# A change to a kernel

A Trainium2 kernel in Tile. Each change is traced through the code before it is run; then its result is given, and at the end why.

## The inputs

From the reference program:

~~~python
D_MODEL = 1024
BATCH = 1
SEQ = 256
DEPTH = 2
D_MIX = D_MODEL
D_A = D_MIX // 4
H_A = 4
HD_A = D_A // H_A
CHUNK = 128
D_B = D_MIX // 2
H_B = 4
DH_B = D_B // (2 * H_B)
D_C = D_MIX // 4
G_C = 4
GD_C = D_C // G_C
POOL_WINDOWS = (2, 4, 8, 16)
D_IN = 2 * D_A + 3 * D_B + D_C
Q_BLOCK = 128
NUM_BUCKETS = 32
MAX_EXACT = NUM_BUCKETS // 2
MAX_DISTANCE = 128
D_FF = 2816
N_EXPERTS = 8
TOP_K = 2
D_FF_EXPERT = 3584
N_DENSE = (DEPTH + 1) // 2
N_MOE = DEPTH // 2
ALPHA = (2 * DEPTH) ** 0.25
BETA = (8 * DEPTH) ** -0.25
EPS = 1e-5
kernel_name = "hybrid_gmlp_diffattn_pool_moe_deepnorm"
F32 = jnp.float32
_drawn_inputs = setup_inputs
def setup_inputs(seed: int = 0) -> dict:
    key = jax.random.key(seed)
    ks = jax.random.split(key, 24)
    nrm = lambda k, shape, sc: jax.random.normal(k, shape, F32) * sc
    return {
        "x": nrm(ks[0], (BATCH, SEQ, D_MODEL), 1.0),
        "w_in": nrm(ks[1], (DEPTH, D_MODEL, D_IN), D_MODEL ** -0.5),
        "w_out": nrm(ks[2], (DEPTH, D_MIX, D_MODEL), BETA * D_MIX ** -0.5),
        "gmlp_ws": nrm(ks[3], (DEPTH, H_A, CHUNK, CHUNK), CHUNK ** -0.5),
        "gmlp_bs": 1.0 + nrm(ks[4], (DEPTH, H_A, CHUNK), 0.02),
        "lam_q1": nrm(ks[5], (DEPTH, DH_B), 0.1),
        "lam_k1": nrm(ks[6], (DEPTH, DH_B), 0.1),
        "lam_q2": nrm(ks[7], (DEPTH, DH_B), 0.1),
        "lam_k2": nrm(ks[8], (DEPTH, DH_B), 0.1),
        "diff_subln_g": 1.0 + nrm(ks[9], (DEPTH, 2 * DH_B), 0.02),
        "rel_bias": nrm(ks[10], (NUM_BUCKETS, H_B), 0.5),
        "pool_w": nrm(ks[11], (DEPTH, G_C, GD_C, GD_C), GD_C ** -0.5),
        "pool_scale": 1.0 + nrm(ks[12], (DEPTH, D_C), 0.1),
        "ln1_g": 1.0 + nrm(ks[13], (DEPTH, D_MODEL), 0.02),
        "ln1_b": nrm(ks[14], (DEPTH, D_MODEL), 0.02),
        "ln2_g": 1.0 + nrm(ks[15], (DEPTH, D_MODEL), 0.02),
        "ln2_b": nrm(ks[16], (DEPTH, D_MODEL), 0.02),
        "ffn_w1": nrm(ks[17], (N_DENSE, D_MODEL, D_FF), D_MODEL ** -0.5),
        "ffn_w3": nrm(ks[18], (N_DENSE, D_MODEL, D_FF), D_MODEL ** -0.5),
        "ffn_w2": nrm(ks[19], (N_DENSE, D_FF, D_MODEL), BETA * D_FF ** -0.5),
        "router_w": nrm(ks[20], (N_MOE, D_MODEL, N_EXPERTS), D_MODEL ** -0.5),
        "moe_w1": nrm(ks[21], (N_MOE, N_EXPERTS, D_MODEL, D_FF_EXPERT), D_MODEL ** -0.5),
        "moe_w3": nrm(ks[22], (N_MOE, N_EXPERTS, D_MODEL, D_FF_EXPERT), D_MODEL ** -0.5),
        "moe_w2": nrm(ks[23], (N_MOE, N_EXPERTS, D_FF_EXPERT, D_MODEL), BETA * D_FF_EXPERT ** -0.5),
    }
def setup_inputs(seed=0):
    import zlib
    import numpy as np
    out = dict(_drawn_inputs(seed))
    spreads = {}
    factors = {'gmlp_bs': 26.165, 'lam_q1': 2.706, 'diff_subln_g': 7.128, 'pool_scale': 3.912}
    for name, (base, spread) in spreads.items():
        noise = np.random.default_rng([zlib.crc32(name.encode()), seed]).standard_normal(out[name].shape)
        drawn = base * np.exp(spread * noise) if base else spread * noise
        out[name] = __import__('jax').numpy.asarray(drawn.astype(out[name].dtype))
    for name, factor in factors.items():
        out[name] = (out[name] * factor).astype(out[name].dtype)
    return out
~~~

## The kernel

This version passes the check below. Parts that the changes do not touch are left out, as marked.

~~~python
import math
from contextlib import ExitStack
import numpy as np
import concourse.bass as bass
import concourse.tile as tile
from concourse import mybir
from concourse._compat import with_exitstack
from concourse.masks import make_identity
F32 = mybir.dt.float32
F32R = mybir.dt.float32r
I32 = mybir.dt.int32
AF = mybir.ActivationFunctionType
ALU = mybir.AluOpType
AX = mybir.AxisListType
ENG = mybir.EngineType
P = 128
D = 1024
S = 256
KC = D // P
DEPTH = 2
H = 4
D_FF = 2816
NE = 8
FE = 3584
ALPHA = (2 * DEPTH) ** 0.25
EPS = 1e-5
NEG = -1.0e30
WINDOWS = (2, 4, 8, 16)
UW = 1024
# ... lines 30 to 33 left out
def trunk_kernel(ctx: ExitStack, tc: tile.TileContext, x, w_in, w_out, gmlp_ws, gmlp_bs, lam_q1, lam_k1,
                 lam_q2, lam_k2, diff_subln_g, rel_bias, pool_w, pool_scale, ln1_g, ln1_b, ln2_g, ln2_b,
                 ffn_w1, ffn_w3, ffn_w2, router_w, moe_w1, moe_w3, moe_w2, k_misc, k_band, k_hot, out):
    nc = tc.nc
    V, A, G, T = nc.vector, nc.scalar, nc.gpsimd, nc.tensor
    raws = ctx.enter_context(tc.tile_pool(name="raws", bufs=RAW))
    splits = ctx.enter_context(tc.tile_pool(name="splits", bufs=HL))
    keep = ctx.enter_context(tc.tile_pool(name="keep", bufs=1))
    small = ctx.enter_context(tc.tile_pool(name="small", bufs=4))
    dram = ctx.enter_context(tc.tile_pool(name="dram", bufs=1, space=bass.MemoryType.DRAM))
    ps = ctx.enter_context(tc.tile_pool(name="ps", bufs=4, space=bass.MemoryType.PSUM))
    def rot(name="rot"):
        return ps.tile([P, 512], F32, tag="rot", name=name)
    def acc(name="acc"):
        return ps.tile([P, 512], F32, tag="acc", name=name)
    def w2k(name, dt=F32):
        return work[0].tile([P, 512], dt, tag="w2k", name=name)
    def f32(ap):
        return ap.bitcast(F32)
    units = []
    def add_k(w, k0, nk, c0, nco):
# ... lines 55 to 62 stand in the diff
                w1, w3, w2, f0, nf = blk
                for w in (w1, w3):
                    add_k(w, 0, KC, f0, nf)
# ... lines 66 to 72 stand in the diff
            add_k(w_in[l], 0, 8, c0, 256)
        for r in W_OUT_ROWS:
            add_k(w_out[l], r, 2, 0, D)
        add_ffn(ffn_blocks if l % 2 == 0 else moe_blocks)
    state = {"load": 0, "split": 0, "use": 0, "done": 0}
    raw_t, hl_t = {}, {}
    def pump_loads(limit=RAW):
        while state["load"] < len(units) and state["load"] - state["split"] < limit:
            u = state["load"]
            src, a = units[u]
            t = raws.tile([P, UW], F32, tag="raw", name=f"raw{u}")
# ... lines 84 to 86 left out
    def pump(limit=HL):
        pump_loads()
        while state["split"] < len(units) and state["split"] - state["done"] < limit:
            u = state["split"]
            t = raw_t.pop(u)
            hi = splits.tile([P, UW], F32R, tag="hi", name=f"hi{u}")
            lo = splits.tile([P, UW], F32R, tag="lo", name=f"lo{u}")
            A.activation(hi, t, AF.Copy)
            (G if POOL and u % POOL == POOL - 1 else V).tensor_tensor(lo, t, f32(hi), op=ALU.subtract)
            hl_t[u] = (hi, lo)
            state["split"] += 1
            pump_loads()
    def take(n):
        got = []
        for _ in range(n):
            u = state["use"]
            state["use"] += 1
            a = units[u][1]
            got.append(tuple(t.rearrange("p (a b) -> p a b", a=a) for t in hl_t.pop(u)))
        return got
    def done(n):
        state["done"] += n
        pump()
    def passes(us, xh, xl, cols=slice(None)):
        pairs, k0 = [], 0
        for wh, wl in us:
            ks = range(wh.shape[1])
            pairs += [(x_(k0 + k), wh[:, k, cols]) for k in ks for x_ in (xh, xl)]
            pairs += [(xh(k0 + k), wl[:, k, cols]) for k in ks]
            k0 += len(ks)
        return pairs
    def mm(o, pairs, start=True, stop=True):
        for i, (st, mv) in enumerate(pairs):
            T.matmul(o, st, mv, start=start and i == 0, stop=stop and i == len(pairs) - 1)
    def split_to(hi, lo, src):
        A.activation(hi, src, AF.Copy)
        V.tensor_tensor(lo, src, f32(hi), op=ALU.subtract)
    xcur = keep.tile([P, 2, D], F32, name="xcur")
    for tb in range(2):
# ... lines 126 to 142 left out
    prep = pre.enter_context(tc.tile_pool(name="prep", bufs=1))
# ... lines 144 to 157 left out
    band = prep.tile([P, 4, 384], F32, name="band")
    nc.sync.dma_start(out=band, in_=k_band)
    wpool = prep.tile([P, DEPTH, 2, P], F32, name="wpool")
# ... lines 161 to 165 left out
    def bcast(v):
        ts = []
        for i in range(2):
            t = w2k("lnp")
            nc.gpsimd.dma_start(out=t, in_=bass.AP(tensor=v.tensor, offset=v.offset + 512 * i, ap=[[0, P], [1, 512]]))
            ts.append(t)
        return ts
    def xt_tiles(name):
        return (keep.tile([P, KC, S], F32R, tag="xTh", name=name + "h"),
                keep.tile([P, KC, S], F32R, tag="xTl", name=name + "l"))
    def transpose_x(dst, tb, c0, c1, plain=None):
        for c in range(c0, c1, 4):
            pt = rot("pxT")
            for k in range(4):
                T.transpose(pt[:, k * P:(k + 1) * P], xcur[:, tb, (c + k) * P:(c + k + 1) * P], ident)
            v = pt.rearrange("p (k t) -> p k t", k=4)
            sl = slice(tb * P, (tb + 1) * P)
            if plain is not None:
                A.activation(plain[:, c:c + 4, :], v, AF.Copy)
            if dst is not None:
                split_to(dst[0][:, c:c + 4, sl], dst[1][:, c:c + 4, sl], v)
    xT = xt_tiles("xT0")
    transpose_x(xT, 0, 0, 8)
    pump(1)
    transpose_x(xT, 1, 0, 8)
    pump()
    colT = prep.tile([P, 14], F32, name="colT")
    tbias = prep.tile([P, H, 384], F32, name="tbias")
    def parameters():
        pc = rot("pcols")
        T.transpose(pc[:, 0:14], cols, ident[0:14, 0:14])
        V.tensor_copy(colT, pc[:, 0:14])
        rbb = w2k("rbb")[0:33, :].rearrange("p (h t) -> p h t", h=H)
        V.tensor_copy(rbb, rb[:, :, None].to_broadcast([33, H, P]))
        scratch = dram.tile([H, P, 384], F32, name="scratch")
        for h in range(H):
            pr = rot("pR")
            T.matmul(pr[:, 0:384], rbb[:, h, :], hot, start=True, stop=True)
            rr = w2k("rr")
            A.activation(rr[:, 0:384], pr[:, 0:384], AF.Copy)
            nc.gpsimd.dma_start(out=scratch[h], in_=rr[:, 0:384])
            sc = scratch[h]
# ... lines 208 to 227 stand in the diff
            us = take(2)
            pq = rot("p" + nm)
            for hh in range(2):
                mm(pq[:, hh * S:(hh + 1) * S],
                   [(w, d) for d, w in passes(us, lambda k: xh[:, k, :], lambda k: xl[:, k, :],
                                              slice(hh * P, (hh + 1) * P))])
            t = w2k(nm)
            A.activation(t, pq, AF.Copy)
            qkv[nm] = t.rearrange("p (h t) -> p h t", h=2)
            done(2)
# ... lines 238 to 244 stand in the diff
            pS = [acc("pS") for _ in range(2)]
            e = prep.tile([P, 2, 384], F32, tag="e", name="e", bufs=4)
            for qb in range(2):
                nk = P * (qb + 1)
                for m in range(2):
                    sl = slice(m * 64, (m + 1) * 64)
                    T.matmul(pS[m][:, qb * P:qb * P + nk], q[sl, h % 2, qb * P:(qb + 1) * P], k[sl, h % 2, 0:nk],
# ... lines 252 to 280 stand in the diff
                for kb in range(qb + 1):
                    i = qb + kb
                    T.matmul(po[:, h * P:(h + 1) * P], aT[h][:, i * P:(i + 1) * P],
                             vt[h // 2][:, kb * 256 + (h % 2) * P:kb * 256 + (h % 2) * P + P],
# ... lines 285 to 292 stand in the diff
            V.tensor_reduce(ms, sq.rearrange("p (h d) -> p h d", h=H), axis=AX.X, op=ALU.add)
            G.tensor_scalar(ms, ms, 1.0 / P, EPS, op0=ALU.mult, op1=ALU.add)
            G.tensor_tensor(ms, ms, mhalf[:, 0:H], op=ALU.pow)
            V.tensor_tensor(ov, ov, ms[:, :, None].to_broadcast([P, H, P]), op=ALU.mult)
            pt = acc("poT")
            for h in range(H):
                T.transpose(pt[:, h * P:(h + 1) * P], o[:, h * P:(h + 1) * P], ident)
            for q in range(2):
                hi, lo = mix[1 + q]
                pv = pt[:, q * S:(q + 1) * S].rearrange("p (h t) -> p h t", h=2)
                ts = slice(qb * P, (qb + 1) * P)
                A.activation(hi[:, :, ts], pv, AF.Copy, scale=gl)
                V.scalar_tensor_tensor(lo[:, :, ts], pv, gl, f32(hi)[:, :, ts], op0=ALU.mult, op1=ALU.subtract)
# ... lines 306 to 330 stand in the diff
        junk = w2k("junk")[:, 0:64]
        for i in range(2):
            V.scalar_tensor_tensor(junk, lamv[:, 2 * i, l], 1.0, lamv[:, 2 * i + 1, l], op0=ALU.mult, op1=ALU.mult,
                                   accum_out=ssum[:, i:i + 1])
        nlam = small.tile([P, 1], F32, tag="nlam", name="nlam")
        A.activation(ssum, ssum, AF.Exp)
        V.scalar_tensor_tensor(nlam, ssum[:, 1:2], -lami, ssum[:, 0:1], op0=ALU.add, op1=ALU.subtract)
        gl = small.tile([P, 1], F32, tag="gl", name="gl")
        V.tensor_scalar(gl, colT[:, 8 + l:9 + l], 1.0 - lami, None, op0=ALU.mult)
        wsT = prep.tile([P, H, P], F32, tag="wsT", name="wsT")
        wm = ws_l[:, l]
        G.affine_select(out=wm, in_=wm, pattern=[[0, H], [-1, P]], compare_op=ALU.is_ge, fill=0.0, base=0,
                        channel_multiplier=1)
        unit_T("q0")
        pw = acc("pw")
# ... lines 346 to 381 stand in the diff
        v8 = v.rearrange("p (a d) -> p a d", d=64)
        sv = small.tile([P, 8], F32, tag="sv", name="sv")
        V.tensor_reduce(sv, v8, axis=AX.X, op=ALU.add)
        V.tensor_scalar(sv, sv, -1.0 / 64, None, op0=ALU.mult)
        V.tensor_tensor(v8, v8, sv[:, :, None].to_broadcast([P, 8, 64]), op=ALU.add)
        sq = w2k("sqv")
        A.activation(sq, v, AF.Square)
        V.tensor_reduce(sv, sq.rearrange("p (a d) -> p a d", d=64), axis=AX.X, op=ALU.add)
# ... lines 390 to 409 stand in the diff
            T.matmul(pg[:, h * P:(h + 1) * P].rearrange("p (a d) -> p a d", a=2), wsT[:, h, :],
                     v3[:, :, h * 64:(h + 1) * 64], start=True, stop=True)
        ya = w2k("ya")
        for h in range(H):
            V.scalar_tensor_tensor(ya.rearrange("p (a c) -> p a c", a=2)[:, :, h * 64:(h + 1) * 64],
                                   pg[:, h * P:(h + 1) * P].rearrange("p (a d) -> p a d", a=2),
# ... lines 416 to 460 stand in the diff
        pt = rot("pgT")
        for c in range(nf // P):
            T.transpose(pt[:, c * P:(c + 1) * P], g[:, c * P:(c + 1) * P], ident)
        gh, gl_ = w2k("gTh", F32R), w2k("gTl", F32R)
        split_to(gh[:, 0:nf], gl_[:, 0:nf], pt[:, 0:nf])
        return gh, gl_
    def y_mm(accs, gh, gl_, us, first, last):
# ... lines 468 to 474 stand in the diff
        tsl = [slice(tb * P, (tb + 1) * P) for tb in range(2)]
        gs = {}
        for j in range(n):
            nf = ffn_blocks[j][4]
            nu = nf // P
            if j == 0:
                w1, w3 = take(nu), take(nu)
                gs[j] = []
                for tb in range(2):
                    p1, p3 = rot("h1"), rot("h3")
# ... lines 485 to 496 stand in the diff
            for tb in range(2):
                p1 = rot("h1")
                h_mm(p1, xh, xl, tsl[tb], w1, nf)
                s = w2k("s")
                A.activation(s[:, 0:nf], p1[:, 0:nf], AF.Silu)
                ss.append(s)
            done(nu)
            gT = [turn_g(gs[j - 1][tb], ffn_blocks[j - 1][4]) for tb in range(2)]
            w3 = take(nu)
            for tb in range(2):
                p3 = rot("h3")
                h_mm(p3, xh, xl, tsl[tb], w3, nf)
                V.tensor_tensor(ss[tb][:, 0:nf], ss[tb][:, 0:nf], p3[:, 0:nf], op=ALU.mult)
            gs[j] = ss
            done(nu)
            w2 = take(ffn_blocks[j - 1][4] // P)
            if j < n - 1:
                for tb in range(2):
                    y_mm(accs[tb], *gT[tb], w2, j == 1, False)
                done(len(w2))
            else:
# ... lines 518 to 556 stand in the diff
    counts = moe.tile([P, NE], I32, name="counts")
# ... lines 558 to 564 stand in the diff
        V.tensor_copy(lg, pl[:, tb * NE:(tb + 1) * NE])
        lj = lg[:, None, :].to_broadcast([P, NE, NE])
        le = lg[:, :, None].to_broadcast([P, NE, NE])
        c1 = w2k("c1")[:, 0:64].rearrange("p (a b) -> p a b", a=NE)
        c2 = w2k("c2")[:, 0:64].rearrange("p (a b) -> p a b", a=NE)
        V.tensor_tensor(c1, lj, le, op=ALU.is_gt)
        V.tensor_tensor(c2, lj, le, op=ALU.is_equal)
        V.tensor_tensor(c2, c2, tri8, op=ALU.mult)
        V.tensor_tensor(c1, c1, c2, op=ALU.add)
        rank = small.tile([P, NE], F32, tag="rank", name="rank")
        V.tensor_reduce(rank, c1, axis=AX.X, op=ALU.add)
        V.tensor_scalar(sel[:, tb], rank, 2.0, None, op0=ALU.is_lt)
        mx = small.tile([P, 1], F32, tag="mxr", name="mxr")
        V.tensor_reduce(mx, lg, axis=AX.X, op=ALU.max, negate=True)
        A.activation(lg, lg, AF.Exp, bias=mx)
        sm = small.tile([P, 1], F32, tag="smr", name="smr")
        V.scalar_tensor_tensor(lg, lg, 1.0, sel[:, tb], op0=ALU.mult, op1=ALU.mult, accum_out=sm)
        V.reciprocal(sm, sm)
        V.tensor_scalar(gates[:, tb], lg, sm, None, op0=ALU.mult)
    pk = rot("pslot")
    T.matmul(pk[:, 0:NE], upper, sel[:, 0], start=True, stop=True)
    T.matmul(pk[:, NE:2 * NE], ones, sel[:, 0], start=True, stop=False)
    T.matmul(pk[:, NE:2 * NE], upper, sel[:, 1], start=False, stop=True)
    T.matmul(pk[:, 2 * NE:3 * NE], ones, sel[:, 0], start=True, stop=False)
    T.matmul(pk[:, 2 * NE:3 * NE], ones, sel[:, 1], start=False, stop=True)
    V.tensor_copy(counts, pk[:, 2 * NE:3 * NE])
    few = moe.tile([P, 2, NE], F32, name="few")
    V.tensor_scalar(few[:, 0], pk[:, 2 * NE:3 * NE], 64.5, None, op0=ALU.is_lt)
# ... lines 593 to 598 stand in the diff
    warm = small.tile([P, 1], F32, tag="warm", name="warm")
    A.activation(warm, gates[:, 1, 0:1], AF.Silu)
    xgs = [[moe.tile([P, KC, P], F32R, tag=f"xg{q}{i}", name=f"xg{q}{i}") for i in range(4)] for q in range(2)]
    gs = [[moe.tile([P, 512], F32, tag=f"g{q}{i}", name=f"g{q}{i}") for i in range(2)] for q in range(2)]
    hB = [moe.tile([P, 512], F32, tag=f"hB{i}", name=f"hB{i}") for i in range(2)]
    gT = [moe.tile([P, 512], F32R, tag=f"gT{i}", name=f"gT{i}") for i in range(4)]
    yacc = [[acc("py") for _ in range(2)] for _ in range(2)]
    for t in xgs[0] + xgs[1]:
        G.memset(f32(t)[:, 0, 0:1], 0.0)
    for t in gs[0] + gs[1] + hB:
        G.memset(t[:, 0:1], 0.0)
    for t in gT:
        G.memset(f32(t)[:, 0:1], 0.0)
# ... lines 612 to 614 left out
    cnt = [nc.values_load(counts[0:1, e:e + 1], engines=[ENG.PE, ENG.Activation, ENG.DVE], min_val=0, max_val=S,
                          skip_runtime_bounds_check_because=why) for e in range(NE)]
    def evac_gather(xg, i0, phi, plo, c, narrow):
        a, b_ = phi.rearrange("p (k t) -> p k t", k=4), plo.rearrange("p (k t) -> p k t", k=4)
        if narrow:
            A.activation(xg[i0][:, c:c + 4, 0:64], a[:, :, 0:64], AF.Copy)
            A.activation(xg[i0][:, c:c + 4, 64:128], b_[:, :, 64:128], AF.Copy)
        else:
            A.activation(xg[i0][:, c:c + 4, :], a, AF.Copy)
            A.activation(xg[i0 + 1][:, c:c + 4, :], b_, AF.Copy)
    def gather_sel(e):
        iot = w2k("iot")[:, 0:S]
        for b_ in range(2):
            sl = slice(b_ * P, (b_ + 1) * P)
            V.scalar_tensor_tensor(iot[:, sl], fold[:, sl], few[:, b_, e:e + 1], iota[:, sl], op0=ALU.mult, op1=ALU.add)
        se = moe.tile([P, 2, S], F32R, tag="se", name="se")
        for tb in range(2):
            V.tensor_scalar(se[:, tb], iot, slot[:, tb, e:e + 1], None, op0=ALU.is_equal)
        st = moe.tile([P, 2, S], F32R, tag="ste", name="ste", bufs=2)
# ... lines 634 to 639 left out
    def gather(e, se, c):
        xg = xgs[e % 2]
        def block(b_, narrow):
            pair = []
            for i in range(2):
                pgt = rot("pxg")
                for k in range(4):
                    for tb in range(2):
                        T.matmul(pgt[:, k * P:(k + 1) * P], x1[i][:, tb, (c + k) * P:(c + k + 1) * P],
                                 se[:, tb, b_ * P:(b_ + 1) * P], start=(tb == 0), stop=(tb == 1))
                pair.append(pgt)
            evac_gather(xg, 2 * b_, *pair, c, narrow)
        by_count(cnt[e], block)
    def evac_y(accs):
        yh = [w2k("yh", F32R) for _ in range(2)]
        yl = [w2k("yl", F32R) for _ in range(2)]
        for hf in range(2):
            split_to(yh[hf], yl[hf], accs[hf])
        return yh, yl
    def scatter(e, sb, y, st):
        yh, yl = y
        for tb in range(2):
            for hf in range(2):
                po = rot("psc")
                T.matmul(po, st[:, sb, tb * P:(tb + 1) * P], yh[hf], start=True, stop=False)
                T.matmul(po, st[:, sb, tb * P:(tb + 1) * P], yl[hf], start=False, stop=True)
                xs = xcur[:, tb, hf * 512:(hf + 1) * 512]
                V.scalar_tensor_tensor(xs, po, gates[:, tb, e:e + 1], xs, op0=ALU.mult, op1=ALU.add)
# ... lines 668 to 670 left out
        with cond.Else():
            block(0, False)
            with tc.If(n > P):
                with tc.If(n <= 192) as c2:
                    block(1, True)
                with c2.Else():
                    block(1, False)
    nb = FE // 512
    n = NE * nb
    every = slice(0, P)
# ... lines 681 to 686 stand in the diff
        pt = rot("pgT")
        if narrow:
            for k, h in enumerate((g, hB[b_])):
                for c in range(4):
                    T.matmul(pt[:, k * 256 + c * 64:k * 256 + (c + 1) * 64], h[:, c * P:(c + 1) * P], pairs,
                             start=True, stop=True)
            t = w2k("t")[:, 0:256]
            A.activation(t, pt[:, 0:256], AF.Silu)
            V.tensor_tensor(t, t, pt[:, 256:512], op=ALU.mult)
            tv = t.rearrange("p (c t) -> p c t", c=4)
            h3 = hi.rearrange("p (c t) -> p c t", c=4)
            V.tensor_copy(h3[:, :, 0:64], tv)
            V.tensor_tensor(h3[:, :, 64:128], tv, f32(hi).rearrange("p (c t) -> p c t", c=4)[:, :, 0:64], op=ALU.subtract)
        else:
            for c in range(4):
                T.transpose(pt[:, c * P:(c + 1) * P], g[:, c * P:(c + 1) * P], ident)
            split_to(hi, lo, pt)
    def h_block(xg, b_, narrow, us, name):
        ph = rot(name)
        if narrow:
            x0 = xg[2 * b_]
            mm(ph, [(x0[:, 2 * i + k, :], w[:, k, :]) for i in range(4) for w in us[i] for k in range(2)])
        else:
            h_mm(ph, xg[2 * b_], xg[2 * b_ + 1], every, us, 512)
        return ph
    def y_block(accs, j, b_, narrow, us, first, last):
        hi, lo = gT[2 * b_], gT[2 * b_ + 1]
        if narrow:
            for hf in range(2):
                mm(accs[hf], [(hi[:, i * P:(i + 1) * P], w[:, 0, hf * 512:(hf + 1) * 512]) for i in range(4) for w in us[i]],
                   first, last)
        else:
            y_mm(accs, hi, lo, us, first, last)
    ctx.enter_context(tc.manual_schedule())
    y_e = None
    for j in range(n + 1):
        e, i = divmod(j, nb)
        pe, pi = divmod(j - 1, nb)
        if j < n:
            xg = xgs[e % 2]
            us = take(4)
            def h1(b_, narrow):
                ph = h_block(xg, b_, narrow, us, "h1")
# ... lines 730 to 735 left out
            done(4)
        if j < n:
            us = take(4)
            def h3(b_, narrow):
                ph = h_block(xg, b_, narrow, us, "h3")
                if narrow:
                    A.activation(hB[b_], ph, AF.Copy)
                else:
                    d = gs[j % 2][b_]
                    V.tensor_tensor(d, d, ph, op=ALU.mult)
            by_count(cnt[e], h3)
            done(4)
        if j:
            us = take(4)
# ... lines 750 to 757 left out
            by_count(cnt[e], lambda b_, narrow: turn_block(j, b_, narrow))
        if e + 1 < NE:
            if i == 2:
                sel_e[e + 1] = gather_sel(e + 1)
            elif i in (3, 4):
                gather(e + 1, sel_e[e + 1][0], 4 * (i - 3))
        if j:
            done(4)
    scatter(NE - 1, 0, y_e, sel_e[NE - 1][1])
    with tc.If(cnt[NE - 1] > P):
# ... lines 768 to 775 stand in the diff
    misc[:, 0:128] = r[:, None] < r[None, :]
    misc[:, 128:384] = np.arange(256)[None, :]
    misc[:, 384:640] = -64.0 * ((np.arange(256) // 64) % 2)[None, :]
    e = np.arange(NE)
    misc[:, 640:704] = (e[None, :] < e[:, None]).astype(np.float32).reshape(1, 64)
    misc[:, 704:768] = (r[:, None] % 64) == np.arange(64)[None, :]
    band = np.zeros((P, 4, 384), np.float32)
    s, t = np.arange(P)[:, None], np.arange(256)[None, :]
    for g, w in enumerate(WINDOWS):
        cnt = np.minimum(t + 1, w).astype(np.float32)
        inside = (t >= s) & (t - s < w)
        band[:, g, 0:256] = inside * (np.float32(1) / cnt) - (s == t)
        t2 = t[:, 0:128]
        inside = (t2 >= s) & (t2 - s < w)
        band[:, g, 256:384] = inside * np.float32(1.0 / w) - (s == t2)
    dist = 255 - np.arange(384)
    nn = np.maximum(dist, 0)
    nf = np.maximum(nn, 1).astype(np.float32)
    large = 16 + (np.log(nf / np.float32(16)) / np.float32(math.log(128 / 16)) * np.float32(16)).astype(np.int32)
# ... lines 795 to 801 left out
    return {"k_misc": misc, "k_band": band, "k_hot": hot}
_INS = ["x", "w_in", "w_out", "gmlp_ws", "gmlp_bs", "lam_q1", "lam_k1", "lam_q2", "lam_k2", "diff_subln_g", "rel_bias",
        "pool_w", "pool_scale", "ln1_g", "ln1_b", "ln2_g", "ln2_b", "ffn_w1", "ffn_w3", "ffn_w2", "router_w",
        "moe_w1", "moe_w3", "moe_w2"]
_OUTS = [((1, S, D), "float32")]
def kernel(**inputs):
# ... lines 808 to 813 left out
    for name, v in data.items():
        a = np.ascontiguousarray(v)
        arrays[f"in_{name}_dram"] = a
        args.append(nc.dram_tensor(f"in_{name}_dram", a.shape, mybir.dt.from_np(a.dtype), kind="ExternalInput").ap())
    for i, (shape, dtype) in enumerate(_OUTS):
        dt = mybir.dt.from_np(np.dtype(dtype))
        args.append(nc.dram_tensor(f"out_{i}_dram", shape, dt, kind="ExternalOutput").ap())
# ... lines 821 to 824 left out
~~~

## The check

Each version is built for the chip and then run in the instruction-level simulator with its race detector on. The run must end, and the outputs must be finite and agree with the reference within bounds. A version can fail by a data race, a semaphore race, a deadlock, NaN or inf, wrong values, a read of memory that it has not written, or a refusal by the build. The simulator fills memory that was never written with NaN and refuses most reads of bytes that still belong to an earlier tile. Tile gives a tile its slot at its first write; tiles of one tag take their slots in the order in which the code first writes them, while other ready work may be reordered; a deadlock over slots is found when the kernel is built.

## Change 1, to the kernel above

~~~diff
--- before.py
+++ after.py
@@ -55,8 +55,8 @@
         step = UW // nco
         for k in range(k0, k0 + nk, step):
             units.append((w[k * P:(k + step) * P, c0:c0 + nco].rearrange("(c p) f -> p c f", p=P), step))
-    W_IN_COLS = [2048, 1536, 512, 1024, 768, 1280, 256, 0, 1792]
-    W_OUT_ROWS = [6, 0, 2, 4]
+    W_IN_COLS = [1536, 1792, 512, 1024, 768, 1280, 256, 0, 2048]
+    W_OUT_ROWS = [2, 4, 0, 6]
     def add_ffn(blocks):
         for j, blk in enumerate(blocks + [None]):
             if blk is not None:
@@ -66,7 +66,7 @@
             if j:
                 w1, w3, w2, f0, nf = blocks[j - 1]
                 add_k(w2, f0 // P, nf // P, 0, D)
-    ffn_blocks = [(ffn_w1[0], ffn_w3[0], ffn_w2[0], f0, nf) for f0, nf in [(0, 256)] + [(f, 512) for f in range(256, D_FF, 512)]]
+    ffn_blocks = [(ffn_w1[0], ffn_w3[0], ffn_w2[0], f0, nf) for f0, nf in [(0, 512), (512, 512), (1024, 256), (1280, 512), (1792, 512), (2304, 512)]]
     moe_blocks = [(moe_w1[0, e], moe_w3[0, e], moe_w2[0, e], f0, 512) for e in range(NE) for f0 in range(0, FE, 512)]
     for l in range(DEPTH):
         for c0 in W_IN_COLS:
@@ -208,20 +208,33 @@
             for o, c0, c1 in ((255, 0, 128), (127, 128, 384)):
                 nc.gpsimd.dma_start(out=tbias[:, h, c0:c1],
                                     in_=bass.AP(tensor=sc.tensor, offset=sc.offset + o, ap=[[383, P], [1, c1 - c0]]))
-    def layer_norm(tb, g, b):
-        st = small.tile([P, 2, 6], F32, tag="st", name="st")
-        for i in range(2):
-            V.bn_stats(st[:, i, :], xcur[:, tb, i * 512:(i + 1) * 512])
-        mv = small.tile([P, 2], F32, tag="mv", name="mv")
-        V.bn_aggr(mv, st)
+    def residual(tb, hf, acc_, sums):
+        xs = xcur[:, tb, hf * 512:(hf + 1) * 512]
+        V.scalar_tensor_tensor(xs, xs, ALPHA, acc_, op0=ALU.mult, op1=ALU.add, accum_out=sums[:, hf:hf + 1])
+    def layer_norm(tb, sums, g, b, after_half=None):
+        nmu = small.tile([P, 2], F32, tag="nmu", name="nmu")
+        V.tensor_scalar(nmu[:, 1:2], sums[:, 0:1], sums[:, 1:2], -1.0 / (32 * D), op0=ALU.add, op1=ALU.mult)
+        V.tensor_scalar(nmu[:, 0:1], sums[:, 0:1], sums[:, 1:2], -1.0 / D, op0=ALU.add, op1=ALU.mult)
+        sq = small.tile([P, 2], F32, tag="sq", name="sq")
         rs = small.tile([P, 1], F32, tag="rs", name="rs")
-        G.tensor_scalar(rs, mv[:, 1:2], EPS, None, op0=ALU.add)
+        halves = [xcur[:, tb, i * 512:(i + 1) * 512] for i in range(2)]
+        for i, v in enumerate(halves):
+            junk = w2k("junk")
+            A.activation(junk, v, AF.Square, bias=nmu[:, 1:2], scale=1.0 / 32, accum_out=sq[:, i:i + 1])
+        for i, v in enumerate(halves):
+            V.scalar_tensor_tensor(v, v, nmu[:, 0:1], g[i], op0=ALU.add, op1=ALU.mult)
+        G.tensor_scalar(rs, sq[:, 0:1], sq[:, 1:2], EPS, op0=ALU.add, op1=ALU.add)
         G.tensor_tensor(rs, rs, mhalf[:, 0:1], op=ALU.pow)
-        for i in range(2):
-            v = xcur[:, tb, i * 512:(i + 1) * 512]
-            V.scalar_tensor_tensor(v, v, mv[:, 0:1], g[i], op0=ALU.subtract, op1=ALU.mult)
+        for i, v in enumerate(halves):
             V.scalar_tensor_tensor(v, v, rs, b[i], op0=ALU.mult, op1=ALU.add)
-    def mixer(l, xT, after_block):
+            if after_half:
+                after_half(i)
+    def add_norm(tb, accs, g, b):
+        sums = small.tile([P, 2], F32, tag="sums", name="sums")
+        for hf in range(2):
+            residual(tb, hf, accs[hf], sums)
+        layer_norm(tb, sums, g, b)
+    def mixer(l, xT, after_block, turn_0, g, b):
         xh, xl = xT
         qkv = {}
         def unit_T(nm):
@@ -238,7 +251,7 @@
         def unit_N(pv, us, tb):
             sl = slice(tb * P, (tb + 1) * P)
             mm(pv[:, tb * 256:(tb + 1) * 256], passes(us, lambda k: xh[:, k, sl], lambda k: xl[:, k, sl]))
-        r1 = [small.tile([P, H], F32, tag="r1", name="r1") for _ in range(2)]
+        rc = small.tile([P, H, 2, 2], F32, tag="rc", name="rc")
         aT = {}
         def soft(h):
             q, k = qkv[f"q{h // 2}"], qkv[f"k{h // 2}"]
@@ -252,29 +265,29 @@
                              start=True, stop=True)
             for m in range(2):
                 V.scalar_tensor_tensor(e[:, m, :], pS[m][:, 0:384], 0.125, tbias[:, h, :], op0=ALU.mult, op1=ALU.add)
+            evs = [e[:, :, 0:P], e[:, :, P:3 * P]]
+            mx = small.tile([P, 2, 2], F32, tag="mx", name="mx")
+            sm = small.tile([P, 2, 2], F32, tag="sm", name="sm")
             for qb in range(2):
-                nk = P * (qb + 1)
-                ev = e[:, :, qb * P:qb * P + nk]
-                mx = small.tile([P, 2], F32, tag="mx", name="mx")
-                V.tensor_reduce(mx, ev, axis=AX.X, op=ALU.max, negate=True)
-                sm = small.tile([P, 2], F32, tag="sm", name="sm")
+                V.tensor_reduce(mx[:, qb], evs[qb], axis=AX.X, op=ALU.max, negate=True)
                 for m in range(2):
-                    A.activation(ev[:, m, :], ev[:, m, :], AF.Exp, bias=mx[:, m:m + 1], accum_out=sm[:, m:m + 1])
-                rc = small.tile([P, 2], F32, tag="rc", name="rc")
-                V.reciprocal(rc, sm)
-                V.tensor_copy(r1[qb][:, h:h + 1], rc[:, 0:1])
-                cf = small.tile([P, 1], F32, tag="cf", name="cf")
-                V.scalar_tensor_tensor(cf, sm[:, 0:1], nlam, rc[:, 1:2], op0=ALU.mult, op1=ALU.mult)
-                V.scalar_tensor_tensor(ev[:, 0, :], ev[:, 1, :], cf, ev[:, 0, :], op0=ALU.mult, op1=ALU.add)
+                    A.activation(evs[qb][:, m, :], evs[qb][:, m, :], AF.Exp, bias=mx[:, qb, m:m + 1],
+                                 accum_out=sm[:, qb, m:m + 1])
+            V.reciprocal(rc[:, h], sm)
+            cf = small.tile([P, 2], F32, tag="cf", name="cf")
+            V.scalar_tensor_tensor(cf, sm[:, :, 0], nlam, rc[:, h, :, 1], op0=ALU.mult, op1=ALU.mult)
+            for qb in range(2):
+                ev = evs[qb]
+                V.scalar_tensor_tensor(ev[:, 0, :], ev[:, 1, :], cf[:, qb:qb + 1], ev[:, 0, :],
+                                       op0=ALU.mult, op1=ALU.add)
             aT[h] = e
         def turn(h):
             pa = acc("pa")
             for i in range(3):
                 T.transpose(pa[:, i * P:(i + 1) * P], aT[h][:, 0, i * P:(i + 1) * P], ident)
             t = w2k("aT")
-            V.tensor_copy(t[:, 0:384], pa[:, 0:384])
+            A.activation(t[:, 0:384], pa[:, 0:384], AF.Copy)
             aT[h] = t
-        o_n = []
         def attend(qb):
             po = acc("po")
             for h in range(H):
@@ -285,8 +298,8 @@
                              start=(kb == 0), stop=(kb == qb))
             o = w2k("o")
             ov = o.rearrange("p (h d) -> p h d", h=H)
-            V.tensor_tensor(ov, po.rearrange("p (h d) -> p h d", h=H), r1[qb][:, :, None].to_broadcast([P, H, P]),
-                            op=ALU.mult)
+            V.tensor_tensor(ov, po.rearrange("p (h d) -> p h d", h=H),
+                            rc[:, :, qb, 0][:, :, None].to_broadcast([P, H, P]), op=ALU.mult)
             sq = w2k("sq")
             A.activation(sq, o, AF.Square)
             ms = small.tile([P, H], F32, tag="ms", name="ms")
@@ -306,25 +319,22 @@
         def mix_pair():
             return [w2k("mix", F32R).rearrange("p (c t) -> p c t", c=2) for _ in range(2)]
         mix = [None] * 4
-        wc, wv0 = take(2), take(2)
-        pcc, pv = rot("pcc"), rot("pV0")
+        wv = [take(2) for _ in range(2)]
+        pvs = [rot("pV") for _ in range(2)]
         if l == 0:
-            for tb in range(2):
-                unit_N(pcc, wc, tb)
-            for tb in range(2):
-                unit_N(pv, wv0, tb)
+            for q in range(2):
+                for tb in range(2):
+                    unit_N(pvs[q], wv[q], tb)
+            parameters()
         else:
             for tb in range(2):
-                unit_N(pcc, wc, tb)
-                unit_N(pv, wv0, tb)
+                for q in range(2):
+                    unit_N(pvs[q], wv[q], tb)
                 if tb == 0:
                     after_block()
-        if l == 0:
-            parameters()
-        ct, v0 = w2k("ct"), w2k("V0")
-        A.activation(ct, pcc, AF.Copy)
-        A.activation(v0, pv, AF.Copy)
-        vt = [v0]
+        vt = [w2k("V") for _ in range(2)]
+        for q in range(2):
+            A.activation(vt[q], pvs[q], AF.Copy)
         done(4)
         lami = 0.8 - 0.6 * math.exp(-0.3 * l)
         ssum = small.tile([P, 2], F32, tag="lsum", name="lsum")
@@ -346,36 +356,19 @@
         for h in range(H):
             T.transpose(pw[:, h * P:(h + 1) * P], wm[:, h, :], ident)
         A.activation(wsT, pw.rearrange("p (h t) -> p h t", h=H), AF.Copy)
-        pp = acc("pp")
-        for g in range(4):
-            o = (g % 2) * 64
-            q = g // 2
-            T.matmul(pp[o:o + 64, q * S:(q + 1) * S], ct[:, g * 64:(g + 1) * 64], band[:, g, 0:256],
-                     start=True, stop=False)
-            T.matmul(pp[o:o + 64, q * S + P:(q + 1) * S], ct[:, 256 + g * 64:256 + (g + 1) * 64], band[:, g, 256:384],
-                     start=False, stop=True)
-        yc = w2k("yc")
-        A.activation(yc, pp, AF.Copy)
         unit_T("k0")
-        pz = acc("pz")
-        for q in range(2):
-            T.matmul(pz[:, q * S:(q + 1) * S], wpool[:, l, q, :], yc[:, q * S:(q + 1) * S], start=True, stop=True)
-        mix[3] = mix_pair()
-        for q in range(2):
-            scl = colT[:, 10 + 2 * l + q:11 + 2 * l + q]
-            hi, lo = mix[3]
-            A.activation(hi[:, q, :], pz[:, q * S:(q + 1) * S], AF.Copy, scale=scl)
-            V.scalar_tensor_tensor(lo[:, q, :], pz[:, q * S:(q + 1) * S], scl, f32(hi)[:, q, :],
-                                   op0=ALU.mult, op1=ALU.subtract)
+        soft(0)
         unit_T("q1")
-        soft(0)
+        soft(1)
         unit_T("k1")
-        soft(1)
+        soft(2)
         pv = rot("pv")
         w = take(2)
         unit_N(pv, w, 0)
         turn(0)
+        soft(3)
         unit_N(pv, w, 1)
+        turn(1)
         v = w2k("v")
         A.activation(v, pv, AF.Gelu)
         done(2)
@@ -390,20 +383,25 @@
         G.tensor_scalar(sv, sv, 1.0 / 64, EPS, op0=ALU.mult, op1=ALU.add)
         G.tensor_tensor(sv, sv, mhalf, op=ALU.pow)
         V.tensor_tensor(v8, v8, sv[:, :, None].to_broadcast([P, 8, 64]), op=ALU.mult)
-        soft(2)
         pu = rot("pu")
         w = take(2)
         unit_N(pu, w, 0)
-        turn(1)
+        turn(2)
+        turn(3)
+        mix[1], mix[2] = mix_pair(), mix_pair()
+        attend(0)
         unit_N(pu, w, 1)
         u = w2k("u")
         A.activation(u, pu, AF.Gelu)
         done(2)
-        soft(3)
-        pv = rot("pV1")
+        attend(1)
+        pcc = rot("pcc")
         w = take(2)
-        unit_N(pv, w, 0)
-        turn(2)
+        unit_N(pcc, w, 0)
+        unit_N(pcc, w, 1)
+        ct = w2k("ct")
+        A.activation(ct, pcc, AF.Copy)
+        done(2)
         v3 = v.rearrange("p (a c) -> p a c", a=2)
         pg = acc("pg")
         for h in range(H):
@@ -416,45 +414,54 @@
                                    colT[:, l * H + h:l * H + h + 1],
                                    u.rearrange("p (a c) -> p a c", a=2)[:, :, h * 64:(h + 1) * 64],
                                    op0=ALU.add, op1=ALU.mult)
-        unit_N(pv, w, 1)
-        v1 = w2k("V1")
-        A.activation(v1, pv, AF.Copy)
-        vt.append(v1)
+        ws = [take(2) for _ in range(3)]
+        accs = [[rot("ph") for _ in range(2)] for _ in range(2)]
+        def out_rows(tb, i):
+            hi, lo = mix[W_OUT_ROWS[i] // 2]
+            sl = slice(tb * P, (tb + 1) * P)
+            for hf in range(2):
+                mm(accs[tb][hf], passes(ws[i], lambda k: hi[:, k, sl], lambda k: lo[:, k, sl],
+                                        slice(hf * 512, (hf + 1) * 512)), i == 0, i == 3)
+        out_rows(0, 0)
+        pp = acc("pp")
+        for gr in range(4):
+            o = (gr % 2) * 64
+            q = gr // 2
+            T.matmul(pp[o:o + 64, q * S:(q + 1) * S], ct[:, gr * 64:(gr + 1) * 64], band[:, gr, 0:256],
+                     start=True, stop=False)
+            T.matmul(pp[o:o + 64, q * S + P:(q + 1) * S], ct[:, 256 + gr * 64:256 + (gr + 1) * 64], band[:, gr, 256:384],
+                     start=False, stop=True)
+        yc = w2k("yc")
+        A.activation(yc, pp, AF.Copy)
+        out_rows(1, 0)
         done(2)
-        turn(3)
-        pt = rot("pya")
+        pt = acc("pya")
         for tb in range(2):
             for c in range(2):
                 T.transpose(pt[:, c * S + tb * P:c * S + (tb + 1) * P], ya[:, tb * 256 + c * P:tb * 256 + (c + 1) * P], ident)
         mix[0] = mix_pair()
         split_to(mix[0][0], mix[0][1], pt.rearrange("p (c t) -> p c t", c=2))
-        mix[1], mix[2] = mix_pair(), mix_pair()
-        ws = [take(2) for _ in range(4)]
-        def out_rows(accs, i, tb):
-            hi, lo = mix[W_OUT_ROWS[i] // 2]
-            sl = slice(tb * P, (tb + 1) * P)
-            for hf in range(2):
-                mm(accs[hf], passes(ws[i], lambda k: hi[:, k, sl], lambda k: lo[:, k, sl],
-                                    slice(hf * 512, (hf + 1) * 512)), i == 0, i == 3)
-        attend(0)
-        accs = [[rot("ph") for _ in range(2)] for _ in range(2)]
-        out_rows(accs[0], 0, 0)
-        attend(1)
-        for i in range(1, 4):
-            out_rows(accs[0], i, 0)
-        g = bcast(ln1_g[l])
-        b = bcast(ln1_b[l])
-        for i in range(4):
-            out_rows(accs[1], i, 1)
-            if i == 0:
-                residual(0, accs[0])
-                layer_norm(0, g, b)
-            done(2)
-        return accs[1], g, b
-    def residual(tb, accs):
-        for hf in range(2):
-            xs = xcur[:, tb, hf * 512:(hf + 1) * 512]
-            V.scalar_tensor_tensor(xs, xs, ALPHA, accs[hf], op0=ALU.mult, op1=ALU.add)
+        pz = acc("pz")
+        for q in range(2):
+            T.matmul(pz[:, q * S:(q + 1) * S], wpool[:, l, q, :], yc[:, q * S:(q + 1) * S], start=True, stop=True)
+        mix[3] = mix_pair()
+        for q in range(2):
+            scl = colT[:, 10 + 2 * l + q:11 + 2 * l + q]
+            hi, lo = mix[3]
+            A.activation(hi[:, q, :], pz[:, q * S:(q + 1) * S], AF.Copy, scale=scl)
+            V.scalar_tensor_tensor(lo[:, q, :], pz[:, q * S:(q + 1) * S], scl, f32(hi)[:, q, :],
+                                   op0=ALU.mult, op1=ALU.subtract)
+        out_rows(0, 1)
+        ws.append(take(2))
+        out_rows(0, 2)
+        out_rows(0, 3)
+        add_norm(0, accs[0], g, b)
+        out_rows(1, 1)
+        done(2)
+        out_rows(1, 2)
+        turn_0()
+        out_rows(1, 3)
+        add_norm(1, accs[1], g, b)
     def h_mm(ph, xh, xl, tsl, us, nf):
         mm(ph[:, 0:nf], passes(us, lambda k: xh[:, k, tsl], lambda k: xl[:, k, tsl]))
     def turn_g(g, nf):
@@ -468,7 +475,7 @@
         for hf in range(2):
             mm(accs[hf], passes(us, lambda k: gh[:, k * P:(k + 1) * P], lambda k: gl_[:, k * P:(k + 1) * P],
                                 slice(hf * 512, (hf + 1) * 512)), first, last)
-    def dense_ffn(xT, after_block, after_y):
+    def dense_ffn(xT, after_block, after_y, between):
         xh, xl = xT
         accs = [[acc("py") for _ in range(2)] for _ in range(2)]
         n = len(ffn_blocks)
@@ -485,12 +492,14 @@
                     h_mm(p1, xh, xl, tsl[tb], w1, nf)
                     s = w2k("s")
                     A.activation(s[:, 0:nf], p1[:, 0:nf], AF.Silu)
+                    if tb:
+                        done(nu)
                     h_mm(p3, xh, xl, tsl[tb], w3, nf)
                     V.tensor_tensor(s[:, 0:nf], s[:, 0:nf], p3[:, 0:nf], op=ALU.mult)
                     gs[j].append(s)
                     if tb == 0:
                         after_block()
-                done(2 * nu)
+                done(nu)
                 continue
             ss = []
             w1 = take(nu)
@@ -518,39 +527,41 @@
                 w2b = take(nu)
                 for tb in range(2):
                     y_mm(accs[tb], *gT[tb], w2, False, False)
+                    if tb:
+                        between()
+                        done(len(w2))
                     if tb == 0:
                         gT2 = [turn_g(gs[j][t], nf) for t in range(2)]
                     y_mm(accs[tb], *gT2[tb], w2b, False, True)
                     after_y(tb, accs[tb])
-                done(len(w2) + len(w2b))
-    acc1, g, b = mixer(0, xT, lambda: None)
-    x1T = xt_tiles("x1T")
-    transpose_x(x1T, 0, 0, 8)
-    residual(1, acc1)
-    layer_norm(1, g, b)
+                done(len(w2b))
+    x1T = []
+    def turn_x1():
+        x1T.append(xt_tiles("x1T"))
+        transpose_x(x1T[0], 0, 0, 8)
+    mixer(0, xT, None, turn_x1, bcast(ln1_g[0]), bcast(ln1_b[0]))
+    done(4)
     g2, b2 = bcast(ln2_g[0]), bcast(ln2_b[0])
     xT1 = []
-    def after_y(tb, accs):
-        residual(tb, accs)
-        layer_norm(tb, g2, b2)
-        if tb == 0:
-            xT1.append(xt_tiles("xT1"))
-    dense_ffn(x1T, lambda: transpose_x(x1T, 1, 0, 8), after_y)
+    def between():
+        xT1.append(xt_tiles("xT1"))
+        transpose_x(xT1[0], 0, 0, 8)
+    dense_ffn(x1T[0], lambda: transpose_x(x1T[0], 1, 0, 8), lambda tb, accs: add_norm(tb, accs, g2, b2), between)
     xT = xT1[0]
-    transpose_x(xT, 0, 0, 8)
-    acc1, g, b = mixer(1, xT, lambda: transpose_x(xT, 1, 0, 8))
-    residual(1, acc1)
-    layer_norm(1, g, b)
+    x1p = []
+    def turn_x2():
+        x1p.append(keep.tile([P, KC, S], F32, tag="xTl", name="x1T"))
+        transpose_x(None, 0, 0, 8, plain=x1p[0][:, :, 0:P])
+    mixer(1, xT, lambda: transpose_x(xT, 1, 0, 8), turn_x2, bcast(ln1_g[1]), bcast(ln1_b[1]))
     pre.close()
     moe = ctx.enter_context(tc.tile_pool(name="moe", bufs=1))
     work[0] = ctx.enter_context(tc.tile_pool(name="mwork", bufs=7))
     rw = moe.tile([P, KC, NE], F32, name="rw")
     nc.gpsimd.dma_start(out=misc, in_=k_misc)
     nc.gpsimd.dma_start(out=rw, in_=router_w[0].rearrange("(c p) e -> p c e", p=P))
-    x1T = [moe.tile([P, KC, P], F32, tag=f"xg0{tb}", name=f"x1T{tb}") for tb in range(2)]
-    for tb in range(2):
-        transpose_x(None, tb, 0, 8, plain=x1T[tb])
-    x1 = (keep.tile([P, 2, D], F32R, tag="xTh", name="x1h"), keep.tile([P, 2, D], F32R, tag="xTl", name="x1l"))
+    x1T = x1p[0]
+    transpose_x(None, 1, 0, 8, plain=x1T[:, :, P:S])
+    x1h = keep.tile([P, 2, D], F32R, tag="xTh", name="x1h")
     sel = moe.tile([P, 2, NE], F32, name="sel")
     gates = moe.tile([P, 2, NE], F32, name="gates")
     slot = moe.tile([P, 2, NE], F32, name="slot")
@@ -558,7 +569,7 @@
     pl = rot("plog")
     for tb in range(2):
         for k in range(KC):
-            T.matmul(pl[:, tb * NE:(tb + 1) * NE], x1T[tb][:, k, :], rw[:, k, :],
+            T.matmul(pl[:, tb * NE:(tb + 1) * NE], x1T[:, k, tb * P:(tb + 1) * P], rw[:, k, :],
                      start=(k == 0), stop=(k == KC - 1))
     for tb in range(2):
         lg = small.tile([P, NE], F32, tag="lg", name="lg")
@@ -593,6 +604,7 @@
     V.tensor_scalar(few[:, 1], pk[:, 2 * NE:3 * NE], 192.5, None, op0=ALU.is_lt)
     V.scalar_tensor_tensor(slot, pk[:, 0:2 * NE].rearrange("p (a e) -> p a e", a=2), 1.0, sel, op0=ALU.add, op1=ALU.mult)
     V.tensor_scalar(slot, slot, -1.0, None, op0=ALU.add)
+    x1 = (x1h, keep.tile([P, 2, D], F32R, tag="xTl", name="x1l"))
     for tb in range(2):
         split_to(x1[0][:, tb], x1[1][:, tb], xcur[:, tb])
     V.tensor_scalar(xcur, xcur, ALPHA, None, op0=ALU.mult)
@@ -681,6 +693,7 @@
     sel_e = {0: gather_sel(0)}
     gather(0, sel_e[0][0], 0)
     gather(0, sel_e[0][0], 4)
+    done(4)
     def turn_block(j, b_, narrow):
         hi, lo = gT[2 * b_], gT[2 * b_ + 1]
         g = gs[j % 2][b_]
@@ -768,8 +781,13 @@
         scatter(NE - 1, 1, evac_y(yacc[1]), sel_e[NE - 1][1])
     g2, b2 = bcast(ln2_g[1]), bcast(ln2_b[1])
     for tb in range(2):
-        layer_norm(tb, g2, b2)
-        nc.sync.dma_start(out=out[0, tb * P:(tb + 1) * P, :], in_=xcur[:, tb, :])
+        sums = small.tile([P, 2], F32, tag="sums", name="sums")
+        for hf in range(2):
+            V.tensor_reduce(sums[:, hf:hf + 1], xcur[:, tb, hf * 512:(hf + 1) * 512], axis=AX.X, op=ALU.add)
+        def store(hf):
+            hs = slice(hf * 512, (hf + 1) * 512)
+            nc.sync.dma_start(out=out[0, tb * P:(tb + 1) * P, hs], in_=xcur[:, tb, hs])
+        layer_norm(tb, sums, g2, b2, store)
 def shape_constants():
     misc = np.zeros((P, 768), np.float32)
     r = np.arange(P)
~~~

### Trace

1. The diff in order.
- `W_IN_COLS` and `W_OUT_ROWS` are reordered, and `ffn_blocks` becomes 512, 512, 256, 512, 512, 512.
- `residual` now sums through `accum_out`, `layer_norm` takes sums (small tags nmu, sq, sums; w2k `junk`), and `add_norm` is new.
- `mixer` takes `turn_0, g, b`, so four w2k tiles stay live longer. `r1` becomes `rc` [P,4,2,2]; `mx`, `sm`, `cf` widen; `turn` copies on ScalarE.
- V blocks come first, the pool branch moves late, and `out_rows` interleaves on four rot banks. `pya` moves to tag acc.
- `dense_ffn` calls `done` earlier and gains `between`.
- The driver holds `x1p` in tag xTl and creates `x1l` later. One `done(4)` follows each mixer. The final norm stores by halves.

2. Unit order against `take`. The columns are u 0, v 256, q 512 and 768, k 1024 and 1280, V 1536 and 1792, c 2048. The new list gives V0, V1, q0, k0, q1, k1, v, u, c. The code takes `wv` twice, then `unit_T` q0, k0, q1, k1, then `pv`, `pu`, `pcc`. Each item is two units of four chunks, so they match. `W_OUT_ROWS = [2, 4, 0, 6]` gives mix indices 1, 2, 0, 3 through `W_OUT_ROWS[i] // 2`; rows 256 to 767 are the attention outputs held in mix[1] and mix[2]. The order agrees.

3. FFN blocks. The sizes sum to 2816 and n stays 6. For nf=512 the step is 2, giving 4 units for each of w1 and w3, and `nu = 4`; for block 2, nf=256 gives step 4, 2 units, and `nu = 2`. w2 has nf/128 units. At j=3, `ffn_blocks[j - 1][4] // P` is 2, and `turn_g` uses the same nf of 256. Consumption follows the printed order: w1, w3, then the previous w2.

4. Does any `done` release a unit still to be read, or a `take` outrun the splits? In block 0, `if tb: done(nu)` follows the second h1 product, so w1 has no later reader. In the last block `done(len(w2))` follows `y_mm(accs[1], *gT[1], w2, ...)`. In the mixer, three takes hold 6 units; `done(2)` after `out_rows(1, 0)` closes ws[0]; `ws.append(take(2))` makes 6 again; `done(2)` after `out_rows(1, 1)` closes ws[1]. The four left are ws[2] and ws[3], matched by the outer `done(4)` before the next take in each layer. The peak held is 8 (block 0), which the old `ws` with four takes of 2 also needed. Counts balance.

5. PSUM, rot tag, 4 slots. `accs` in the mixer are all four. Who asks for rot while they are held? pp, pya and pz all use `acc`. The next rot writer is `turn_0`'s `pxT`, placed after `add_norm(0, accs[0], g, b)`, whose two `residual` reads free accs[0]. Those reads need only `out_rows(0, 3)`, issued earlier. With two slots, the two transpose groups proceed. `pcc`, `pu` and `pv` were copied out before. No cycle.

6. PSUM, acc tag. pS, pa, po, poT, pg, pp, pya, pz each have an evacuating reader right after. In `pp`, gr=0 starts on quadrants 0-1 and completes before gr=2 starts there, so although the Trainium skill's PSUM page says `first_mm` clears bits over the bank in those quadrants, no open group is cut. In `out_rows` each accumulator has a bank to itself, started at i=0 only.

7. Could the long-lived g and b starve w2k? The slot count stands in left-out lines. At `o` of `attend(0)` the live set is g, b (4), vt (2), aT (4), v, o, sq: 13. At mix it is 15 with o and sq gone, then u makes 16. But `po` of `attend(1)` reads only aT and vt and needs only an acc slot, so it can run and free six tiles. The old code had 14 at its mix write and 14 in the last FFN block (gT 4, ss 2, gT2 4, g2/b2 4). At `add_norm(0)`, g/b 4 and mix 8 stand with one or two junk tiles, but mix[1] has had its last read in `out_rows(1, 0)`, so 12 suffice. No forced cycle appears, though the size is unseen.

8. Softmax. pS columns 0:128 hold qb 0 and 128:384 hold qb 1; `evs` slices exactly these. `mx[:, qb]` is [P,2] over m. `V.reciprocal(rc[:, h], sm)` is [P,2,2] on both sides. `cf` multiplies sm of m=0, nlam and rc of m=1 for both qb, as before; `rc[:, :, qb, 0]` replaces r1. Every h is written before `attend(0)`, since `soft(3)` precedes it. q1 exists at `soft(2)`, as does k1. `turn(2)` and `turn(3)` precede `attend(0)`, and `mix[1], mix[2]` are assigned before it. The four `e` buffers cover four heads.

9. Norm values. `nmu[:, 1:2]` is -mean/32, and Square with scale 1/32 sums (x-mean)²/1024, the variance for D=1024. Both halves plus EPS go to GpSimd, all SBUF operands. `(v + nmu0) * g`, then `* rs + b`, is the norm. Does `accum_out` sum when op1 is add? The λ dot products and the router sum use it with op1=mult and come out as sums, so it adds the results in either case. VectorE reads one PSUM tensor in `residual`, which is allowed.

10. Rewritten keep tiles. `turn_x1` and `turn_x2` write xTh/xTl after the last reader of the mixer input, `unit_N(pcc, w, 1)`. `between` writes xT1 after every h product of x1T, and its source xcur[:, 0] was normed by `after_y(0, ...)`. `x1p` takes columns 0:128 in the mixer and `plain=x1T[:, :, P:S]` fills the rest before the router matmuls. `x1l`, same tag, is created after those matmuls. All bytes read are written.

11. Names and tail. The pool loop uses `gr`, leaving parameter `g` intact. `parameters()` runs before `gl` and `soft`. `after_block` is None only for l=0, which never calls it. At the end, bcast 4 plus junk 2 fits mwork's 7. `store` is called at once with its own tb; the two output halves are disjoint. Small-pool tags roughly trade (st, mv, r1 out; nmu, sums, sq in).

12. Weighing. No fault was found on printed lines. The riskiest new access is the four rot banks held across the interleave, closed by `add_norm(0, accs[0], g, b)` standing before `turn_0()`. The remaining doubt is the unseen w2k count under the early broadcasts. The forecast is that the version passes.

Verdict before the run: it passes the check (chance of passing: 85 in 100).

### Result

The version passed the check.

## Why change 1 passed

A near version deadlocked:

~~~text
DeadlockException: Deadlock detected!
Tile hi130_4239 (needed by I-4241, InstActivation from kernel.py::94) is waiting for a slot of tag 'hi' of pool 'splits' (bufs=8); all of that tag's slots are held by hi122_4098, hi123_4104, hi124_4110, hi125_4116, hi126_4122, hi127_4128, hi128_4227, hi129_4233.
Tile raw140_4243 (needed by I-4244, InstDMACopy from kernel.py::84) is waiting for a slot of tag 'raw' of pool 'raws' (bufs=10); all of that tag's slots are held by raw130_3671, raw131_3677, raw132_4102, raw133_4108, raw134_4114, raw135_4120, raw136_4126, raw137_4132, raw138_4231, raw139_4237.
[cut]
~~~

From that version to this one:

~~~diff
--- before.py
+++ after.py
@@ -694,5 +694,5 @@
     gather(0, sel_e[0][0], 0)
     gather(0, sel_e[0][0], 4)
-    done(6)
+    done(4)
     def turn_block(j, b_, narrow):
         hi, lo = gT[2 * b_], gT[2 * b_ + 1]
~~~

The passing version keeps its unit count exact. `mixer` now ends with two pairs taken but not released: `done(2)` appears twice for the four pairs in `ws`, so 4 units stay open. In layer 1 the added `done(4)` after the second `gather` call closes them.

From the code: a layer's mixer uses 18 + 8 = 26 units and the FFN uses 66, so 118 are used when the experts start, with 114 released. `done(4)` makes that 118, and `split - done < limit` lets `pump` split up to hi125.

With `done(6)` the count runs 2 ahead. `pump` emits hi122 to hi127 there. After the first `h1` block, `done(4)` gives 124 instead of 122, so hi128 to hi131 are emitted. The message agrees: hi130 waits while hi122 to hi129 hold all 8 slots. hi122 is the first unit that `h3` reads, and `h3` stands later in the code, under `tc.manual_schedule()`; that the fixed order makes the wait circular is likely. raw140 follows, since raw130 waits for that split. hi126 and hi127 were also early but got slots, likely because that `done` precedes manual scheduling.

The rule here, from the code: under `tc.manual_schedule()`, `done` may count only units whose readers have been issued. The build found this deadlock, so no program reached a chip.

The trace in hindsight. The forecast was right. Step 4 decided it: it counted the four units left in ws[2] and ws[3] and matched them to the outer `done(4)`, the very number that the near version changes. No step that the forecast rests on is false, but one count in step 7 is too high: in the last FFN block `gT[0]` has its last read before `gT2` is built and the transposes read `ss` out first, so 14 tiles are not needed there. Step 7 rested on a left-out slot count for w2k, and step 9 guessed that `accum_out` sums under op1=add from its use with op1=mult. The result settles both for the simulator: no slot deadlock arose and the values agreed. Step 12 ranked the rot banks as riskiest; no run shows a failure there.

To carry over. When a change moves the releases of a counted tile ring across function or phase boundaries, total the takes and releases up to each release, and check that none counts a unit whose reader is issued later, above all where the schedule is manual.
